# A change to a kernel

A Trainium2 kernel in raw Bass. Each change is traced through the code before it is run; then its result is given, and at the end why.

## The inputs

From the reference program:

~~~python
D_MODEL = 1024
BATCH = 1
SEQ = 256
DEPTH = 2
GRID_W = 64
CTX_LEN = 256
D_SSM = 512
SSM_GROUP = 16
N_SSM_GROUPS = D_SSM // SSM_GROUP
SSM_STATE = 64
D_CONV = 512
CONV_WIDTH = 31
CONV_PAD = CONV_WIDTH // 2
D_MIX = D_SSM + D_CONV
D_IN = D_SSM + 2 * D_CONV
D_FF = 2816
N_EXPERTS = 8
TOP_K = 2
D_FF_EXPERT = 2816
N_MOD = 6
EPS = 1e-6
DT_MIN = 1e-3
DT_MAX = 1e-1
kernel_name = "hybrid_s5_conformer_moe_dit"
~~~

The reference program's inputs, by name, type and shape:

~~~text
x: float32 [1, 256, 1024]
c: float32 [1, 1024]
ctx: float32 [1, 256, 1024]
c_ctx: float32 [1024]
w_ada: float32 [2, 1024, 6144]
b_ada: float32 [2, 6144]
g_pre_mix: float32 [2, 1024]
g_post_mix: float32 [2, 1024]
g_pre_ffn: float32 [2, 1024]
g_post_ffn: float32 [2, 1024]
w_in: float32 [2, 1024, 1536]
ssm_lam_re: float32 [2, 2, 32, 64]
ssm_lam_im: float32 [2, 2, 32, 64]
ssm_log_dt: float32 [2, 2, 32]
ssm_b_re: float32 [2, 2, 32, 64, 16]
ssm_b_im: float32 [2, 2, 32, 64, 16]
ssm_c_re: float32 [2, 2, 32, 16, 64]
ssm_c_im: float32 [2, 2, 32, 16, 64]
ssm_d: float32 [2, 512]
ssm_w_glu: float32 [2, 512, 512]
ssm_b_glu: float32 [2, 512]
conv_w: float32 [2, 31, 512]
conv_b: float32 [2, 512]
conv_ln_g: float32 [2, 512]
conv_ln_b: float32 [2, 512]
w_out: float32 [2, 1024, 1024]
ffn_w_gate: float32 [1, 1024, 2816]
ffn_w_up: float32 [1, 1024, 2816]
ffn_w_down: float32 [1, 2816, 1024]
moe_w_router: float32 [1, 1024, 8]
moe_b_router: float32 [1, 8]
moe_w_gate: float32 [1, 8, 1024, 2816]
moe_w_up: float32 [1, 8, 1024, 2816]
moe_w_down: float32 [1, 8, 2816, 1024]
~~~

## The kernel

This version passes the check below. Parts that the changes do not touch are left out, as marked.

~~~python
from contextlib import ExitStack
import concourse.bass as bass
from concourse import mybir
ALU = mybir.AluOpType
ACT = mybir.ActivationFunctionType
AX_X = mybir.AxisListType.X
F32 = mybir.dt.float32
I32 = mybir.dt.int32
U32 = mybir.dt.uint32
P = 128
HP = 64
TWO_PI = 6.283185307179586
# ... lines 13 to 18 left out
def hybrid_backbone(nc, x, c, ctx_in, c_ctx, w_ada, b_ada, g_pre_mix, g_post_mix, g_pre_ffn, g_post_ffn, w_in,
# ... lines 20 to 22 left out
    _, S, D = x.shape
    T = 2 * S
    L = w_ada.shape[0]
    KC = D // P
# ... lines 27 to 34 left out
    CW = conv_w.shape[1]
    PAD = CW // 2
    FF = ffn_gate.shape[2]
    FN = FF // P
# ... lines 39 to 42 left out
    LAT = slice(S, T)
    ALL = slice(0, T)
    assert (S, D, L, DS, G, NS, GH, FN) == (256, 1024, 2, 512, 32, 64, 16, 22) and FE == FF
    with ExitStack() as stack:
        sems = {}
        def sem(name):
            if name not in sems:
                sems[name] = stack.enter_context(nc.semaphore(name))
            return sems[name]
# ... lines 52 to 61 left out
        ps = stack.enter_context(nc.psum_tensor("ps", [P, 8, 512], F32))
# ... lines 63 to 88 left out
        HALF = (slice(0, S), LAT)
# ... lines 90 to 104 left out
        TP = P // 4
# ... lines 106 to 133 left out
        before = sb("before", [P, P])
# ... lines 135 to 145 left out
        a1 = sb("a1", [P, 2, 64])
# ... lines 147 to 234 left out
        def cols(w, a, b, at=0):
            return at, w.shape[0] // P, b - a, w[:, a:b].rearrange("(k p) n -> p k n", p=P)
        FU = FN // 2
        FH = KC // 2
        Sums = view(0, [2, 4, FH, P], "j s k m")
        one_at = view(4096, [33], "x")
        Tsum = view(15872, [3, FH, 2, P], "n k i t")
        B_of = aT[:].rearrange("p k (h i t) -> p k i h t", i=2, h=2)
        def T_of(n):
            return B_of[:, 0:FH, :, 1, :] if n == 3 else Tsum[:, {1: 0, 2: 1, 4: 2}[n]]
# ... lines 245 to 250 left out
        down_T = {n: v.rearrange("p (k h t) -> p k h t", k=2, h=2) for n, v in
                  ((1, std[:]), (2, rstd[:]), (3, dg[:].rearrange("p a x -> p (a x)")), (4, sg[:, 0, :]))}
        y_half = lambda p, j, s: in_tiles(aT[:, 4 * j + 2 * p:4 * j + 2 * p + 2, :])[:, :, s]
        down_sq = [v.rearrange("p (m h t) -> p m h t", m=2, h=2) for v in
                   (work[:, 17408:17920], work[:, 17920:18432], work[:, 18432:18944], sg[:, 1, :],
                    work[:, 15872:16384], work[:, 16384:16896], work[:, 16896:17408], sg[:, 0, :])]
        h_sq = lambda k, s: by_half(hid[:, k, :])[:, 1 - s]
# ... lines 258 to 269 stand in the diff
            if p == 0:
                return 14 * FU + 7 * g + DOWN.index(n) + 1
            if n in (2, 4):
                return 14 * FU + 12 * NG + (2 if n == 2 else 4)
            return 14 * FU + 7 * NG + 5 * g + DOWN.index(n) + 1
        def down_summed(p, g, j):
            return 8 * FU + 8 * (NG * p + g) + j
        def down_combined(p, j):
            return 14 * FU + 7 * p + j
        def down_copied(p, j):
            return 4 * FU + 6 * p + j
# ... lines 281 to 288 left out
        steps, used, at = [], [], {}
        def add_block(l, u, b):
            at["ada", l, u, b] = len(steps)
            steps.append([(0, 2, NU, w_ada[l, 2 * P * b:2 * P * b + 2 * P, NU * u:NU * u + NU]
                           .rearrange("(k p) n -> p k n", p=P))])
            summed = [i for i in SUMMED if SUMMED[i] == (l, u, b)]
            used.append(("ada_part", summed_before(summed[0] + 1)) if summed else
                        ("ada_done", BLOCKS * UNITS.index((l, u)) + b + 1))
# ... lines 297 to 302 left out
        for l in range(L):
            at["in", l] = len(steps)
            steps += [[cols(w_in[l], 512 * i, 512 * i + 512)] for i in range(3)]
            used += [("u_done", 4 * l + 4), ("vg_done", MC * l + MC), ("vg_done", MC * l + MC)]
# ... lines 307 to 311 left out
            at["glu", l] = len(steps)
            steps += [[cols(w_glu[l], 0, DS)]]
            used += [(f"glu_done{l}", MC)]
            at["out", l] = len(steps)
            steps += [[cols(w_out[l], 512 * i, 512 * i + 512)] for i in range(2)]
            used += [("y_done5", 3 + i) if l else ("y_done1", 4 * i + 4 + KC) for i in range(2)]
            if l == 0:
                add_block(*UNITS[3], 0)
                for i in range(FU):
                    if i - 1 in SUMMED:
                        add_block(*SUMMED[i - 1])
# ... lines 323 to 329 stand in the diff
                        steps.append([(1024 * (2 * h + j), nk, 256, ffn_down[0][P * (FU * h + k0):P * (FU * h + k0 + nk),
                                       512 * j + 256 * p:512 * j + 256 * p + 256].rearrange("(k p) n -> p k n", p=P))
                                      for h in range(2) for j in range(2)])
                        used.append(("ffn_p", 14 * FU + 12 * NG + (1, 3, 4)[s] if p else 14 * FU + 14 * s + 14))
        grouped = {at["glu", l]: w_glu[l] for l in range(L)}
        grouped.update({at["out", l] + i: w_out[l][:, 512 * i:512 * i + 512] for l in range(L) for i in range(2)})
        landed = []
        per_slot = [0, 0, 0]
        for n, s in enumerate(steps):
            per_slot[n % 3] += 16 * (len(s) if n not in grouped else MC + (grouped[n].shape[0] > DS))
            landed.append(per_slot[n % 3])
# ... lines 341 to 344 left out
        def weights(n, i=0):
            a, k, w, _ = steps[n][i]
            return slot(n)[:, a:a + k * w].rearrange("p (k w) -> p k w", k=k)
        def sorted_glu(l):
            return slot(at["glu", l])[:, MC * DS:2 * MC * DS].rearrange("p (k w) -> p k w", k=MC)
# ... lines 350 to 426 left out
        for i in range(NI):
            sizes += [rows_per_block(i) * (FE if tiny(i) else 1024)] * blocks_in(i)
            gate_end.append(len(sizes))
# ... lines 430 to 433 left out
            up_end.append(len(sizes))
            n_parts += parts(i)
            turned.append(n_parts)
# ... lines 437 to 442 left out
        ARENA = KC * T + 4 * SLOT
        cell = 256
        places, after = [], []
        taken = {"arena": [-1] * (ARENA // cell), "norms": [-1], "Sg": [-1]}
        head = KC * T // cell
        for n, size in enumerate(sizes):
# ... lines 449 to 451 left out
            options = [(max(taken["arena"][head:head + need_cells]), 0, "arena")]
            if size == 2 * D:
                options.append((taken["norms"][0], 1, "norms"))
                if n >= LATE_FROM:
                    options.append((taken["Sg"][0], 2, "Sg"))
            prev, _, where = min(options)
            if where == "arena":
                places.append((where, head * cell))
                taken[where][head:head + need_cells] = [n] * need_cells
                head += need_cells
            else:
                places.append((where, 0))
                taken[where][0] = n
# ... lines 465 to 469 left out
        def wblock(n):
            where, at_ = places[n % n_blocks]
# ... lines 472 to 505 left out
        def _(sp):
            def load(n):
# ... lines 508 to 510 left out
                if n in grouped:
                    src = by_group(grouped[n][0:DS], 0)
                    for k in range(MC):
                        sp.dma_start(weights(n)[:, k, :], src[k // 2, k % 2]).then_inc(sem(f"ring_in{n % 3}"), 16)
# ... lines 515 to 518 left out
                for i, (_, _, _, src) in enumerate(steps[n]):
                    sp.dma_start(weights(n, i), src).then_inc(sem(f"ring_in{n % 3}"), 16)
# ... lines 521 to 541 left out
            for n in range(len(steps)):
# ... lines 543 to 550 left out
                if n == at["down"] + 2:
                    sp.wait_ge(sem("ffn_p"), 14 * FU)
                    load_b(1)
            def experts(ph, by_rank):
# ... lines 555 to 557 left out
                def load(n, src, order):
# ... lines 559 to 561 left out
                    if ph == 0 and after[m] < 0 and places[m][0] != "Sg":
                        at_ = places[m][1] if places[m][0] == "arena" else ARENA
                        if at_ < SLOT:
                            sp.wait_ge(sem("glu_done1"), MC)
                        elif at_ < 4 * SLOT:
                            sp.wait_ge(sem("y_done5"), 3 if at_ < 2 * SLOT else 4)
                    if after[m] >= 0:
                        sp.wait_ge(sem("block_used"), ph * n_blocks + after[m] + 1)
# ... lines 570 to 610 left out
        def _(pool):
# ... lines 612 to 638 left out
            pool.wait_ge(sem("ffn_p"), 14 * FU)
# ... lines 640 to 654 left out
        def _(act):
# ... lines 656 to 673 left out
            for k in range(KC):
                act.wait_ge(sem("x_turned"), k + 1)
                act.activation(hT[:, k, :], ps[:, 3 + k % 4, :], ACT.Copy).then_inc(sem("x_copied"), 1)
# ... lines 677 to 683 left out
            def copy_w(l, h, qq, banks):
                n = quarter(l, h, qq)
                for i in range(4):
                    act.wait_ge(sem("w_turned"), 4 * n + i + 1)
                    act.activation(Wst[:, i // 2, i % 2, 4 * qq:4 * qq + 4, :],
                                   ps[:, banks[i], :].rearrange("p (q x) -> p q x", q=4), ACT.Copy).then_inc(sem("w_copied"), 1)
            def spread_b(l, h, qq):
                for i in range(4):
                    d, r_ = i // 2, i % 2
                    b = Bb[:, r_, d, HQ * h + 4 * qq:HQ * h + 4 * qq + 4, :].rearrange("p q (s h) -> p q s h", s=1)
                    act.activation(table(l, h, qq, d)[:, r_].rearrange("p q (s h) -> p q s h", h=GH),
                                   b.broadcast_to([P, 4, CL, GH]), ACT.Copy).then_inc(sem("b_spread"), 1)
            def copy_u(l, i):
# ... lines 697 to 709 left out
                act.activation(dst[HP:P], src[:, 1], ACT.Copy).then_inc(sem(f"u_copied{l}"), 1)
# ... lines 711 to 717 left out
            def exchange(l, m):
                act.wait_ge(sem(f"gated{l}"), MC)
                for a in range(2):
                    to, fr = slice(HP * (1 - a), HP * (1 - a) + HP), slice(HP * a, HP * a + HP)
                    act.activation(exchanged(l, m)[to], apad[fr, m, l:2, PAD:PAD + S], ACT.Copy).then_inc(sem("exchanged"), 1)
# ... lines 723 to 741 left out
            def down_copies(p):
                for j, n in enumerate((1, 5)):
                    act.wait_ge(sem("ffn_p"), down_made(p, n))
                    to = y_half(p, 0, 0) if n == 1 else sq[:, 1, :].rearrange("p (m h t) -> p m h t", m=2, h=2)
                    act.activation(to, down_product(n), ACT.Copy).then_inc(sem("ffn_t"), 1)
            def down_square(p, j):
                h, s, done = ((0, 1, 3), (1, 1, 5), (0, 0, 6), (1, 0, 7))[j]
                act.wait_ge(sem("ffn_c"), down_combined(p, done))
                act.activation(down_sq[4 * p + j], y_half(p, h, s), ACT.Square, scale=D ** -0.5).then_inc(sem("ffn_t"), 1)
            def down_root(s, n):
                i = 5 + 2 * (1 - s) + n
                act.wait_ge(sem("stream_sum"), i)
                act.activation(std[:, HALF[s]], ps[:, 7 if s else 3, HALF[n]], ACT.Sqrt, bias=eps_t[:, 0:1]).then_inc(sem("stream_std"), 1)
# ... lines 755 to 784 left out
            def mixed_square(s, k):
                cs = HALF[s]
                act.wait_ge(*(sem("y_copied1"), KC * s + k + 1) if k < KC - 1 else (sem("y_done1"), KC * s + KC))
                act.activation(mixed_sq[:, k, cs], yE[:, k, cs] if k < KC - 1 else ps[:, k % 4, cs], ACT.Square, scale=D ** -0.5)\
                    .then_inc(sem("mixed_sq"), 1)
            def mixed_root(s):
                act.wait_ge(sem("stream_sum"), 2 * s + 1)
                act.activation(std[:, HALF[s]], ps[:, 6, HALF[s]], ACT.Sqrt, bias=eps_t[:, 0:1]).then_inc(sem("stream_std"), 1)
# ... lines 793 to 797 left out
            def added_root(s):
                act.wait_ge(sem("stream_sum"), 2 * s + 2)
                act.activation(std[:, HALF[s]], ps[:, 5 - s, 0:S], ACT.Sqrt, bias=eps_t[:, 0:1]).then_inc(sem("stream_std"), 1)
# ... lines 801 to 843 left out
            def copy_tokens(i0, i1):
                if i0 == 0:
                    act.wait_ge(sem("k_in1"), 16 * 15 * 4)
                for i in range(i0, i1):
# ... lines 848 to 850 left out
                    act.activation(to, ps[:, 2 + i % 3, :], ACT.Copy).then_inc(sem("htok_copied"), 1)
            def token_norm(tt, made, ready, src, total, total_e, to):
                for h in range(2):
# ... lines 854 to 856 left out
                    act.wait_ge(sem("tok_norm"), made + 1 + 2 * h)
# ... lines 858 to 882 left out
            for l in range(L):
# ... lines 884 to 887 left out
                def copy_t1(i):
# ... lines 889 to 891 left out
                    act.activation(T1[:, :, i, :], ps[:, i, :].rearrange("p (g h) -> p g h", h=GH), ACT.Copy).then_inc(sem("t1_copied"), 1)
                def copy_x(h):
                    for i in range(4):
# ... lines 895 to 902 left out
                        act.activation(o, src, ACT.Copy).then_inc(sem("x_states"), 1)
                def copy_r(h, qq, banks):
                    n = 4 * l + 2 * h + qq
                    for i in range(4):
                        act.wait_ge(sem("r_done"), 4 * n + (4 if n == 4 else 2 * (i // 2) + 2))
                        act.activation(R_of[qq][:, i // 2, i % 2], ps[:, banks[i], :].rearrange("p (q x) -> p q x", q=4),
                                       ACT.Copy).then_inc(sem("r_copied"), 1)
                def copy_yt(h, b):
                    act.wait_ge(sem("y_chunks"), 2 * (2 * l + h) + b + 1)
                    n = 2 if l else 4
                    act.activation(yt.rearrange("p t (q h) -> p q t h", h=GH)[:, n * b:n * b + n],
                                   ps[:, b, 0:P * n].rearrange("p (q t h) -> p q t h", q=n, h=GH), ACT.Copy)\
# ... lines 915 to 997 left out
                if l:
                    copy_tokens(3, 6)
                    act.wait_ge(sem("router_mm"), 1)
                    act.activation(crow, ps[0:1, 7, 0:NE], ACT.Copy).then_inc(sem("crow_copied"), 1)
# ... lines 1002 to 1013 left out
                    act.activation(root_tick[:], eps_t[:], ACT.Sqrt)
                    for tt in range(2):
                        token_norms(tt)
                else:
                    mixed_norms()
                    for b in range(2 * FU):
                        if b >= 2:
# ... lines 1021 to 1027 stand in the diff
                                act.activation(sg[:, i, :], sg[:, i, :], ACT.Silu).then_inc(sem("ffn_silu"), 1)
                    down_norms(lambda: copy_half(0))
            act.wait_ge(sem("top2"), 1)
            act.activation(gw[:, :, 1:2], gw[:, :, 0:1], ACT.Exp).then_inc(sem("gate_exp"), 1)
            def experts(ph):
                b0, t0, i0, p0 = ph * n_blocks, ph * n_parts, ph * NI, ph * NH
                def tokens_in(k, slots, src):
                    return act.activation(xg[:, k, slots], src, ACT.Identity, scale=amp[:, 1, 2, k, 1:2],
                                          bias=modT[:, 1, 3 * KC + k, 1:2])
                for k in range(KC):
                    act.wait_ge(sem("gathered"), 2 * KC * ph + 4 * (k // 4) + 4)
                    at_ = (HP + TP) * (k % 4)
                    tokens_in(k, FIRST, ps[:, 4 - 2 * (k // 4), at_:at_ + HP + TP]).then_inc(sem("moved"), 1)
                if ph == 0:
                    act.wait_ge(sem("gain_rows"), 1)
                    act.activation(arow.rearrange("p (b n) -> p b n", b=2), ps[:, 6:8, :], ACT.Copy).then_inc(sem("arow_copied"), 1)
# ... lines 1044 to 1047 left out
                def copy_gates():
                    for i in range(4):
                        act.wait_ge(sem("gates_turned"), 4 * ph + i + 1)
                        act.activation(Gt[:, 4 * (i // 2):4 * (i // 2) + 4, P * (i % 2):P * (i % 2) + P],
                                       ps[:, G_BANK[i % 2], :].rearrange("p (r s) -> p r s", r=4), ACT.Copy).then_inc(sem("moved"), 1)
                    act.wait_ge(sem("moved"), MOVED * ph + MOVED)
                    for q in range(4):
                        act.activation(GtT[TP * q:TP * q + TP], Gt[P - TP:P, NH, :], ACT.Copy)
                def copy_turned(i, j):
# ... lines 1057 to 1061 left out
                    act.activation(to[:, :, 0:rows],
                                   ps[:, 4, 0:P * nt].rearrange("p (t s) -> p t s", t=nt)[:, :, 0:rows],
                                   ACT.Copy).then_inc(sem("h_copied"), 1)
                def copy_y(p):
# ... lines 1066 to 1069 left out
                    if r < NW:
                        for g in range(2):
                            act.activation(yH[:, 512 * g:512 * g + 512], ps[:, 5 + g, :], ACT.Copy).then_inc(sem(f"y_ready{g}"), 1)
                        return
                    for q in range(2):
                        act.activation(yX[TP * (r - NW):TP * (r - NW) + TP, 256 * q:256 * q + 256],
                                       ps[TP * q:TP * q + TP, 6, 0:256], ACT.Copy)
                    for g in range(2):
                        act.activation(yH[HP * g:HP * g + HP, 512 * g:512 * g + 512], ps[HP * g:HP * g + HP, 5, :], ACT.Copy)\
                            .then_inc(sem(f"y_ready{g}"), 1)
                def copy_alone():
                    act.wait_ge(sem("block_used"), b0 + down_end[NI - 1])
                    act.wait_ge(sem("spread"), SPREADS * ph + 4 * (NH - 1))
                    for g in range(2):
                        for q in (2 * g, 2 * g + 1):
                            act.activation(yX[TP * (LAST - NW):TP * (LAST - NW) + TP, 256 * q:256 * q + 256],
                                           ps[TP * q:TP * q + TP, 6, 0:256], ACT.Copy)
                        act.activation(yD[HP * g:HP * g + HP, 512 * g:512 * g + 512], ps[HP * g:HP * g + HP, 5, :], ACT.Copy)\
                            .then_inc(sem(f"y_ready{g}"), 1)
                for i in range(NI):
# ... lines 1090 to 1098 left out
                    for rows, at_, to, n in hidden(i):
                        last = act.activation(hs[rows, to:to + n], ps[rows, 0:2, :].rearrange("p b n -> p (b n)")[:, at_:at_ + n],
# ... lines 1101 to 1111 left out
                act.activation(yT[0:HP], ps[0:HP, 7, 0:256], ACT.Copy).then_inc(sem("y_ready0"), 1)
# ... lines 1113 to 1132 left out
        def _(pe):
            def mm(o, lhs, rhs, start=True, stop=True):
                return pe.matmul(o, lhs, rhs, start=start, stop=stop)
# ... lines 1136 to 1235 left out
            def project_tokens(w_at, lhs, ready):
                for tt in range(2):
                    tok = slice(S + P * tt, S + P * tt + P)
                    for h in range(2):
# ... lines 1240 to 1243 left out
                        w = weights(w_at + h)
                        for j, k in enumerate((*range(MC, KC), *range(MC))):
# ... lines 1246 to 1252 left out
                            last = mm(ps[:, 4 + 2 * tt + h, :], lhs(k, tok), w[:, k, :], j == 0, j == KC - 1)
# ... lines 1254 to 1256 left out
            def modulation(n, b, bank):
# ... lines 1258 to 1260 left out
                else:
                    step_in(n)
                    w = weights(n)
                w = w.rearrange("p k (m j r) -> p k j m r", j=4, r=32)
                for i in range(2):
                    for j in range(4):
                        last = mm(ps[32 * j:32 * j + 32, bank, :], sc[:, 2 * b + i, :], w[:, i, j],
                                  b == 0 and i == 0, b == BLOCKS - 1 and i == 1)
                last.then_inc(sem("ada_done"), 1)
            def summed_modulation(bank, blocks, count):
                pe.wait_ge(sem("ada_part"), summed_before(blocks[-1] + 1))
                for s in range(2):
                    v = mod_sum[s].rearrange("p a i (m j r) -> p j (a i) m r", j=4, r=32)
                    for j in range(4):
                        last = mm(ps[32 * j:32 * j + 32, bank, :], one_at[:, 1 - s:33 - s], v[:, j],
# ... lines 1276 to 1278 left out
            modulation(at["ada", 0, 0, 0], 0, 7)
            norm()
            for b in range(1, BLOCKS):
                modulation(at["ada", 0, 0, b] if b < BLOCKS - 1 else None, b, 7)
# ... lines 1283 to 1287 left out
            def conv(l, m, k0=0, k1=CW):
# ... lines 1289 to 1294 left out
                for s in range(k0, k1):
# ... lines 1296 to 1308 left out
                    if s in placed.get((l, m), ()):
                        layer, u, b = placed[l, m][s]
                        modulation(at["ada", layer, u, b], b, ADA_BANK[layer, u])
            def mixed_sum(s):
                cs = HALF[s]
# ... lines 1314 to 1317 left out
            def added_sum(s):
                for k in range(KC):
                    pe.wait_ge(sem("added_sq"), KC * s + k + 1)
                    last = mm(ps[:, 5 - s, 0:S], ones[:], added_sq[:, k, HALF[s]], k == 0, k == KC - 1)
                last.then_inc(sem("stream_sum"), 1)
            def project_streams(rhs, ready):
                w_at = at["out", 0]
                for s in range(2):
                    for m in range(KC):
                        if s == 0 and m % 4 == 0:
                            step_in(w_at + m // 4)
                        if s or m >= 4:
                            pe.wait_ge(sem("y_copied1"), KC * s + m - 3)
                        w = weights(w_at + m // 4)
                        for j, k in enumerate((*range(MC, KC), *range(MC))):
                            if s == 0 and m == 0:
                                ready(k)
                            last = mm(ps[:, m % 4, HALF[s]], w[:, k, P * (m % 4):P * (m % 4) + P], rhs(k, HALF[s]), j == 0, j == KC - 1)
                        last.then_inc(sem("y_done1"), 1)
                        if s and m == 0:
                            mixed_sum(0)
                        if s and m == 4:
# ... lines 1340 to 1370 stand in the diff
                    make(b, 6, lambda k: s2[:, k, :], lambda k: T_of(2)[:, k])
                    make(b, 3, lambda k: s4[:, k, :], lambda k: B_of[:, FH + k, :, 1, :])
                    make(b, 7, lambda k: s3[:, k, :], lambda k: T_of(3)[:, k])
                    make(b, 4, lambda k: a2[:, FH + k, :], lambda k: T_of(4)[:, k])
                    if b == 2 * BLOCKS:
                        summed_modulation(7, range(1, BLOCKS), BLOCKS - 1)
                    if b == 2 * (SECOND + BLOCKS):
                        pe.wait_ge(sem("mod"), 4)
                        summed_modulation(7, range(SECOND, SECOND + BLOCKS), BLOCKS)
            def down_sum(s):
                o = ps[:, 7 if s else 3, HALF[0]].rearrange("p (h t) -> p h t", h=2)
# ... lines 1382 to 1384 left out
                pe.wait_ge(sem("ffn_t"), down_copied(1, 4 if s else 6))
# ... lines 1386 to 1388 left out
            def next_sum(s, k):
                pe.wait_ge(sem("added_sq"), KC * (3 - s) + k + 1)
                last = mm(ps[:, 7 if s else 3, HALF[1]].rearrange("p (h t) -> p h t", h=2), ones[:], h_sq(k, s), k == 0, k == KC - 1)
                if k == KC - 1:
                    last.then_inc(sem("stream_sum"), 1)
            def strassen_down():
                def bank_free(p, n):
                    if n in (1, 5):
                        pe.wait_ge(sem("ffn_t"), down_copied(0, (n + 3) // 4) if p else 4 * FU - 1 + n // 5)
                    else:
                        pe.wait_ge(sem("ffn_c"), down_combined(0, {6: 1, 3: 2, 7: 4, 2: 6, 4: 7}[n]) if p else
                                   14 * FU - 7 + {2: 1, 6: 2, 3: 3, 7: 5, 4: 7}[n])
                def part(n, k, m, lhs, rhs):
                    return mm(down_product(n)[:, m], lhs, rhs, k == 0 and m == 0, k == FU - 1 and m == 1)
                def blocks(p, s):
                    a11, a21, a12, a22 = [weights(at["down"] + 3 * p + s, i) for i in range(4)]
                    return a11, a12, a21, a22
                for p in range(2):
                    for g, (s, k0, nk) in enumerate(GROUPS):
                        if g == 0 or GROUPS[g - 1][0] != s:
                            step_in(at["down"] + 3 * p + s)
                        a11, a12, a21, a22 = blocks(p, s)
                        r0 = k0 - ROWS[s][0]
                        def make(n, lhs, rhs):
                            if g == 0:
                                bank_free(p, n)
                            for i in range(nk):
                                for m in range(2):
                                    last = part(n, k0 + i, m, lhs(i)[:, P * m:P * m + P], rhs(i))
                            last.then_inc(sem("ffn_p"), 1)
# ... lines 1419 to 1426 left out
                        make(3, lambda i: inner[:, 3, i, :], lambda i: by_half(hid[:, FU + k0 + i, :])[:, 1])
                        pe.wait_ge(sem("ffn_s"), down_summed(p, g, 7))
                        make(7, lambda i: inner[:, 2, i, :], lambda i: down_T[3][:, i])
                        if p == 0:
                            make(2, lambda i: a12[:, r0 + i, :], lambda i: by_half(hid[:, FU + k0 + i, :])[:, 0])
# ... lines 1432 to 1435 left out
                def second(s, between=lambda k: None):
                    a12, (r0, n) = blocks(1, s)[1], ROWS[s]
                    for k in range(r0, r0 + n):
                        for m in range(2):
                            last = part(2, k, m, a12[:, k - r0, P * m:P * m + P], by_half(hid[:, FU + k, :])[:, 0])
                        if k == FU - 1:
                            last.then_inc(sem("ffn_p"), 1)
                        between(k)
                def fourth(s):
# ... lines 1445 to 1448 left out
                    last.then_inc(sem("ffn_p"), 1)
# ... lines 1450 to 1463 left out
            for l in range(L):
                lat = LAT if l else ALL
                n0 = 4 * l
                n_in = at["in", l]
                def project_u(i):
                    w = weights(n_in)
# ... lines 1470 to 1474 left out
                def project_half(i, between=lambda k: None):
                    w, half, pair_ = weights(n_in), 1 - i // 2, i % 2
# ... lines 1477 to 1496 left out
                def project_vg(m, parts=(0, 1)):
                    for i in parts:
# ... lines 1499 to 1501 left out
                        w = weights(n_in + 1 + i)
# ... lines 1503 to 1561 left out
                def over_tiles(name, count, bank):
                    pe.wait_ge(sem(name), count)
                    mm(ps[:, bank, lat], ones[:], rstd[:, lat]).then_inc(sem("ln_sum"), 1)
# ... lines 1565 to 1681 left out
            def experts(ph):
# ... lines 1683 to 1692 left out
                for k in range(KC):
                    at_ = (HP + TP) * (k % 4)
# ... lines 1695 to 1732 left out
                def project_in(n, i, bank, between):
                    r, w = items[i][0], width(i)
                    def last_slots(n, d):
                        lhs = [xg[:, 2 * d + j, SLOT0[r] + HP:SLOT0[r + 1]] for j in range(2)]
# ... lines 1737 to 1741 left out
                    if tiny(i):
                        for k in range(KC):
# ... lines 1744 to 1747 left out
                            lhs = xg[:, k, SLOT0[r]:SLOT0[r + 1]]
                            for c in range(NC):
                                for g in range(CHUNK[c][1] // 256):
                                    at_ = 1024 * c + 256 * g
# ... lines 1752 to 1757 left out
                    for d in range(KC // 2):
# ... lines 1759 to 1762 left out
                        for j in range(2):
                            k = 2 * d + j
                            if heavy(i):
                                lhs = xg[:, k, P * r:P * r + P]
# ... lines 1767 to 1774 left out
                            else:
                                lhs = xg[:, k, SLOT0[r]:SLOT0[r] + HP]
# ... lines 1777 to 1786 left out
                def project_out(n, i, at=0, to=None, between=lambda d: None):
# ... lines 1788 to 1800 left out
                    for d in range(at, to or blocks):
                        pe.wait_ge(block_in(n), landed_at(n))
                        b = wblock(n)
                        for j in range(2):
# ... lines 1805 to 1813 left out
                            for g in range(2):
# ... lines 1815 to 1820 left out
                                else:
                                    at_ = HP * (1 - g)
# ... lines 1823 to 1907 left out
        def _(dve):
# ... lines 1909 to 1938 left out
            for l in range(L):
                for b, k in ((1, 0), (2, 1)):
                    src = ps[:, b, 256 * (b - 1):256 * (b - 1) + MC * L * CW].rearrange("p (m k) -> p m k", m=MC)
                    taken = slice(l * CW + k, (l + 1) * CW, 2)
                    dve.tensor_copy(cwT[:, 0:MT + 1 - k, taken], src[:, 0:MT + 1 - k, taken]).then_inc(sem("par"), 1)
# ... lines 1944 to 2137 left out
            def down_norm(s, n):
                dve.wait_ge(sem("stream_std"), 5 + 2 * (1 - s) + n)
# ... lines 2140 to 2160 left out
            def mixed_copy(s, m):
# ... lines 2162 to 2165 left out
                dve.tensor_copy(yE[:, m, cs], ps[:, m % 4, cs]).then_inc(sem("y_copied1"), 1)
# ... lines 2167 to 2176 left out
            def stream_norm(n, s):
                dve.wait_ge(sem("stream_std"), 2 * s + n)
                link(dve.reciprocal(rstd[:, HALF[s]], std[:, HALF[s]]))
            def mixed_add(s, k0, k1):
                cs, scaled = HALF[s], []
                dve.wait_ge(sem("y_copied1"), KC * s + KC)
# ... lines 2183 to 2195 left out
            def recur(l, h, within=None, after=None):
# ... lines 2197 to 2251 left out
                for d in range(2):
                    for r in range(2):
                        for i in range(2):
                            g = gpre[:, d, r if i == 0 else 1 - r].rearrange("p q (i b) -> p q i b", i=1)[:, :, :, bs].broadcast_to(shape)
                            k = aw[:, i, l, d, qs].rearrange("p q (i b) -> p q i b", b=1).broadcast_to(shape)
                            made = mark(tt_(prods[2 * r + i], g, k, ALU.mult))
# ... lines 2258 to 2270 left out
            for l in range(L):
# ... lines 2272 to 2313 left out
                def own_taps(k0, k1):
                    if k0 == 0:
                        dve.wait_ge(sem(f"gated{l}"), MC)
                    for k in range(k0, k1):
                        w = cwT[:, MT, l * CW + k:l * CW + k + 1]
                        for i in range(2) if l == 0 else (1 - k % 2,):
# ... lines 2320 to 2329 left out
                            tapped.append(mark(ins))
                    if k1 == CW:
                        if l:
                            need(tapped[-1])
                            tapped.append(mark(tt_(aT[:, MC + MT, LAT], aT[:, MC + MT, LAT], aT[:, 2, 0:S], ALU.add)))
# ... lines 2335 to 2338 left out
                def after():
# ... lines 2340 to 2345 left out
                recur(l, 1, within=within, after=after)
# ... lines 2347 to 2379 left out
                if l:
# ... lines 2381 to 2387 left out
                    def new_tokens(tt, made):
# ... lines 2389 to 2391 left out
                        need(made)
# ... lines 2393 to 2427 left out
                else:
# ... lines 2429 to 2447 left out
                    def weight_sums(b):
                        n, j = at["ffn", b // 2], b % 2
                        if j == 0:
                            dve.wait_ge(sem(f"ring_in{n % 3}"), landed[n])
                        if b >= 2:
                            dve.wait_ge(sem("ffn_p"), made(b - 2, 7))
                        a11, a12 = [weights(n, 2 * j)[:, FH * h:FH * h + FH, :] for h in range(2)]
                        a21, a22 = [weights(n, 2 * j + 1)[:, FH * h:FH * h + FH, :] for h in range(2)]
                        o = [Sums[:, j, i] for i in range(4)]
                        tt_(o[0], a21, a22, ALU.add).then_inc(sem("ffn_s"), 1)
                        tt_(o[2], a11, a21, ALU.subtract).then_inc(sem("ffn_s"), 1)
                        dve.wait_ge(sem("ffn_s"), 4 * b + 1)
                        tt_(o[1], o[0], a11, ALU.subtract).then_inc(sem("ffn_s"), 1)
                        dve.wait_ge(sem("ffn_s"), 4 * b + 3)
                        tt_(o[3], a12, o[1], ALU.subtract).then_inc(sem("ffn_s"), 1)
                    def combine(b, out, a, of, after=0, product_of=None):
                        if product_of:
                            dve.wait_ge(sem("ffn_p"), made(b, product_of))
                        if after:
                            dve.wait_ge(sem("ffn_c"), 7 * b + after)
                        tt_(out, a, of, ALU.add).then_inc(sem("ffn_c"), 1)
                    def down_blocks(p, g):
                        s, k0, nk = GROUPS[g]
                        n, r0 = at["down"] + 3 * p + s, k0 - ROWS[s][0]
                        a11, a21, a12, a22 = [weights(n, i)[:, r0:r0 + nk, :] for i in range(4)]
                        b11, b21 = [in_tiles(hid[:, FU * h + k0:FU * h + k0 + nk, :])[:, :, 0] for h in range(2)]
                        b12, b22 = [in_tiles(hid[:, FU * h + k0:FU * h + k0 + nk, :])[:, :, 1] for h in range(2)]
                        return n, nk, (a11, a12, a21, a22), (b11, b12, b21, b22)
                    def buffer_free(p, g, n):
                        if p or g:
                            dve.wait_ge(sem("ffn_p"), down_made(p, n, g - 1) if g else down_made(0, n))
# ... lines 2479 to 2516 left out
                    def combine_down(p, j):
                        y11, y12, y21, y22 = y_half(p, 0, 0), y_half(p, 0, 1), y_half(p, 1, 0), y_half(p, 1, 1)
                        sum1, p5 = [sq[:, i, :].rearrange("p (m h t) -> p m h t", m=2, h=2) for i in range(2)]
                        out, a, of, product_of, copied, after = (
                            (sum1, down_product(6), y11, 6, 1, 0), (y12, down_product(3), p5, 3, 2, 0), (y12, y12, sum1, 0, 0, 2),
                            (sum1, down_product(7), sum1, 7, 0, 3), (y22, p5, sum1, 0, 0, 4),
                            (y11, down_product(2), y11, 2, 0, 0), (y21, down_product(4), sum1, 4, 0, 4))[j - 1]
                        if product_of:
                            dve.wait_ge(sem("ffn_p"), down_made(p, product_of))
                        if copied:
                            dve.wait_ge(sem("ffn_t"), down_copied(p, copied))
                        if after:
                            dve.wait_ge(sem("ffn_c"), down_combined(p, after))
                        tt_(out, a, of, ALU.add).then_inc(sem("ffn_c"), 1)
                    def add_squares(p, s):
                        j = 0 if s else 2
                        dve.wait_ge(sem("ffn_t"), down_copied(p, 3 + j if p else 4 + j))
# ... lines 2534 to 2541 left out
                    first, second = [[B_of[:, FH * j:FH * j + FH, :, h, :] for h in range(2)] for j in range(2)]
                    dve.wait_ge(sem("a_ready2"), KC + FH)
# ... lines 2544 to 2551 left out
                    def weigh(i, first, last):
                        l, u, blk = SUMMED[i]
                        n, before_ = at["ada", l, u, blk], summed_before(i)
                        if first == 0:
# ... lines 2556 to 2559 left out
                            if i == SECOND:
                                dve.wait_ge(sem("ada_done"), BLOCKS * (UNITS.index((1, 0)) + 1))
                        for x in range(first, last):
                            k, s, q = x // 8, x // 4 % 2, x % 4
                            o = mod_sum[s][:, q]
                            w = weights(n)[:, k, 512 * q:512 * q + 512].rearrange("p (i t) -> p i t", i=2)
# ... lines 2566 to 2571 left out
                    for b in range(2 * FU):
# ... lines 2573 to 2575 left out
                        if b + 1 < 2 * FU:
# ... lines 2577 to 2583 left out
                            modulate(1, 0, 7, rowsT)
                        if b == 2 * (SECOND + BLOCKS) + 2:
                            modulate(1, 1, 7, rowsT)
                        if i and j == 0:
                            dve.wait_ge(sem("hid_ready"), 2 * i)
                        first, second = (hid[:, i, :], hid[:, FU + i, :]) if j else (sg[:, 0, :], sg[:, 1, :])
                        c11, c12 = [by_half(first)[:, :, h] for h in range(2)]
# ... lines 2591 to 2615 stand in the diff
                            tt_(second, second, sg[:, 1, :], ALU.mult).then_inc(sem("hid_ready"), 1)
                        if late_part:
                            weigh(i, 2, 5)
                        if full_part:
                            weigh(i, 13, PIECES)
                    dve.wait_ge(sem("hid_ready"), FN)
                    fourth_sum(0, 0)
# ... lines 2623 to 2838 left out
def kernel(**inputs):
# ... lines 2840 to 2845 left out
    for name in _INS:
        a = _np.ascontiguousarray(inputs[name])
        arrays[f"in_{name}_dram"] = a
        args.append(nc.dram_tensor(f"in_{name}_dram", a.shape, _mybir.dt.from_np(a.dtype), kind="ExternalInput").ap())
    for i, (shape, dtype) in enumerate(_OUTS):
        dt = _mybir.dt.from_np(_np.dtype(dtype))
        args.append(nc.dram_tensor(f"out_{i}_dram", shape, dt, kind="ExternalOutput").ap())
# ... lines 2853 to 2856 left out
~~~

## The check

Each version is built for the chip and then run in the instruction-level simulator with its race detector on. The run must end, and the outputs must be finite and agree with the reference within bounds. A version can fail by a data race, a semaphore race, a deadlock, NaN or inf, wrong values, a read of memory that it has not written, or a refusal by the build. The simulator fills memory that was never written with NaN and refuses most reads of bytes that still belong to an earlier tile.

## Change 1, to the kernel above

~~~diff
--- before.py
+++ after.py
@@ -258,12 +258,19 @@
         tok = lambda s, h: slice(S * h + P * s, S * h + P * s + P)
         PRODUCTS = (1, 2, 5, 6, 3, 7, 4)
         DOWN = (1, 5, 6, 3, 7, 2, 4)
-        def product(n):
-            return ps[:, PRODUCTS.index(n), 0:256].rearrange("p (i t) -> p i t", i=2)
+        EARLY = 3
+        def product(b, n):
+            bank, cols = PRODUCTS.index(n), HALF[0]
+            if bank < 2 and 0 < b < EARLY:
+                bank, cols = bank + 2 * b - 2, HALF[1]
+            return ps[:, bank, cols].rearrange("p (i t) -> p i t", i=2)
         def carried(b, n):
             return sq[:, b % 2, 256 * n:256 * n + 256].rearrange("p (i t) -> p i t", i=2)
         def made(b, n):
-            return 7 * b + PRODUCTS.index(n) + 1
+            at_ = PRODUCTS.index(n)
+            if b < EARLY:
+                return 2 * b + at_ + 1 if at_ < 2 else 2 * EARLY + 5 * b + at_ - 1
+            return 7 * b + at_ + 1
         def down_product(n):
             return ps[:, PRODUCTS.index(n), :].rearrange("p (m h t) -> p m h t", m=2, h=2)
         def down_made(p, n, g=NG - 1):
@@ -323,7 +330,7 @@
                     at["ffn", i] = len(steps)
                     steps.append([cols(w, FF // 2 * h + P * i, FF // 2 * h + P * i + P, 2048 * j + 1024 * h)
                                   for j, w in enumerate((ffn_gate[0], ffn_up[0])) for h in range(2)])
-                    used.append(("ffn_p", 14 * i + 14))
+                    used.append(("ffn_p", made(2 * i + 1, PRODUCTS[-1])))
                 at["down"] = len(steps)
                 for p in range(2):
                     for s, (k0, nk) in enumerate(ROWS):
@@ -1021,7 +1028,7 @@
                             act.wait_ge(sem("ffn_c"), 7 * b - 7)
                         for i, n in enumerate((1, 5)):
                             act.wait_ge(sem("ffn_p"), made(b, n))
-                            act.activation(carried(b, i), product(n), ACT.Copy).then_inc(sem("ffn_t"), 1)
+                            act.activation(carried(b, i), product(b, n), ACT.Copy).then_inc(sem("ffn_t"), 1)
                         if b % 2 == 0:
                             for i, n in enumerate((4, 7)):
                                 act.wait_ge(sem("ffn_c"), 7 * b + n)
@@ -1340,31 +1347,38 @@
                             added_sum(0)
             def strassen_in():
                 def make(b, n, lhs, rhs):
-                    if b == 0 and n < 3:
-                        pe.wait_ge(sem("y_copied1"), KC + (5 if n == 1 else 6))
+                    if b < EARLY and n < 3:
+                        pe.wait_ge(sem("y_copied1"), KC + 4 + n + 2 * max(b - 1, 0))
                     if b == 0 and n == 3:
                         pe.wait_ge(sem("stream_std"), 4)
                     if b == 0 and n >= 4:
                         pe.wait_ge(sem("ffn_tokens"), {5: 1, 6: 2, 7: 3, 4: 4}[n])
-                    if b:
+                    if b >= EARLY or b and n >= 3:
                         taken = {2: 1, 6: 2, 3: 3, 7: 5, 4: 7}
                         pe.wait_ge(*(sem("ffn_c"), 7 * b - 7 + taken[n]) if n in taken else
                                    (sem("ffn_t"), 2 * b - 2 + (1, 5).index(n) + 1))
                     for k in range(FH):
                         if b == 0 and n <= 2:
                             pe.wait_ge(sem("a_ready2"), (k if n == 1 else FH + k) + 1)
-                        last = mm(product(n), lhs(k), rhs(k), k == 0, k == FH - 1)
+                        last = mm(product(b, n), lhs(k), rhs(k), k == 0, k == FH - 1)
                     last.then_inc(sem("ffn_p"), 1)
-                for b in range(2 * FU):
+                def first_products(b):
                     i, j = b // 2, b % 2
                     if j == 0:
                         step_in(at["ffn", i])
-                    a1, a2 = weights(at["ffn", i], 2 * j), weights(at["ffn", i], 2 * j + 1)
-                    s1, s2, s3, s4 = [Sums[:, j, n] for n in range(4)]
+                    a1 = weights(at["ffn", i], 2 * j)
                     make(b, 1, lambda k: a1[:, k, :], lambda k: B_of[:, k, :, 0, :])
                     make(b, 2, lambda k: a1[:, FH + k, :], lambda k: B_of[:, FH + k, :, 0, :])
-                    if b == 0:
-                        added_sum(1)
+                first_products(0)
+                added_sum(1)
+                for b in range(1, EARLY):
+                    first_products(b)
+                for b in range(2 * FU):
+                    i, j = b // 2, b % 2
+                    if b >= EARLY:
+                        first_products(b)
+                    a2 = weights(at["ffn", i], 2 * j + 1)
+                    s1, s2, s3, s4 = [Sums[:, j, n] for n in range(4)]
                     pe.wait_ge(sem("ffn_s"), 4 * b + 1)
                     make(b, 5, lambda k: s1[:, k, :], lambda k: T_of(1)[:, k])
                     pe.wait_ge(sem("ffn_s"), 4 * b + 4)
@@ -2591,25 +2605,25 @@
                         c21, c22 = [by_half(second)[:, :, h] for h in range(2)]
                         sum1, p5 = carried(b, 0), carried(b, 1)
                         dve.wait_ge(sem("ffn_t"), 2 * b + 1)
-                        combine(b, c11, product(2), sum1, product_of=2)
+                        combine(b, c11, product(b, 2), sum1, product_of=2)
                         if full_part:
                             weigh(i, 5, 9)
-                        combine(b, sum1, product(6), sum1, after=1, product_of=6)
+                        combine(b, sum1, product(b, 6), sum1, after=1, product_of=6)
                         if full_part:
                             weigh(i, 9, 11)
                         dve.wait_ge(sem("ffn_t"), 2 * b + 2)
-                        combine(b, c12, product(3), p5, product_of=3)
+                        combine(b, c12, product(b, 3), p5, product_of=3)
                         combine(b, c12, c12, sum1, after=3)
                         if late_part:
                             weigh(i, 0, 2)
                         if full_part:
                             weigh(i, 11, 13)
-                        combine(b, sum1, product(7), sum1, after=4, product_of=7)
+                        combine(b, sum1, product(b, 7), sum1, after=4, product_of=7)
                         if j:
                             dve.wait_ge(sem("ffn_silu"), 2 * i + 1)
                             tt_(first, first, sg[:, 0, :], ALU.mult).then_inc(sem("hid_ready"), 1)
                         combine(b, c22, p5, sum1, after=5)
-                        combine(b, c21, product(4), sum1, product_of=4)
+                        combine(b, c21, product(b, 4), sum1, product_of=4)
                         if j:
                             dve.wait_ge(sem("ffn_silu"), 2 * i + 2)
                             dve.wait_ge(sem("ffn_c"), 7 * b + 7)
~~~

### Trace

1. The diff, hunk by hunk.
 - Hunk 1: `EARLY = 3`. `product(b, n)` moves products 1 and 2 of blocks 1 and 2 to `bank + 2*b - 2` with columns `HALF[1]`. `made` is renumbered on semaphore `ffn_p`.
 - Hunk 2: the ring-slot release of each ffn step uses `made(2*i+1, 4)`.
 - Hunk 3: the ScalarE copy reads `product(b, n)`.
 - Hunk 4: TensorE issues products 1 and 2 of blocks 0, 1, 2 ahead of the rest. Their wait becomes `y_copied1 >= KC + 4 + n + 2*max(b-1, 0)`.
 - Hunk 5: the VectorE combines read `product(b, n)`.

2. Numbering of `ffn_p`. PRODUCTS is (1,2,5,6,3,7,4).
 - Firsts: b=0 gives 1, 2; b=1 gives 3, 4; b=2 gives 5, 6.
 - The other five: `6 + 5b + at_ - 1` gives 7..11 for b=0, 12..16 for b=1 and 17..21 for b=2.
 - b=3 starts at 22, which is `7*3+0+1`. The last block b=21 ends at 154 = 14*FU with FU=11.
 - TensorE issue order is 1(0), 2(0), `added_sum(1)`, 1(1), 2(1), 1(2), 2(2), then five each. `added_sum` increments `stream_sum`, not `ffn_p`. Order and numbers agree, and the `down_made` bases stay right.

3. Slot release. For i=0 the old value was 14 and the new one is `made(1,4)` = 6+5+6-1 = 16, the last product of block 1. For i=1, `made(3,4)` = 28 = 14*1+14. Both are sound. `weight_sums(2)` waits for `made(0,7)` = 10, the product that reads `s3` last among the Sums; 5, 6 and 3 precede it at 7, 8, 9. Sound.

4. Could the early issue deadlock? `first_products(2)` needs `step_in(at["ffn", 1])`, a load into a ring slot. The occupant three steps earlier is either an out step or an ada block, and neither release is a product of block 0 or 1 in the printed `used` entries. The exact placement of that ada block's modulation lies in omitted lines. The `y_copied1` waits reach 13, 14 for b=0 and b=1, and 15, 16 for b=2. Sixteen copies exist, made before the stream is squared and summed. No cycle shows.

5. Placement of the results. b=0: product 1 in bank 0 columns 0:256, product 2 in bank 1 columns 0:256. b=1: banks 0 and 1, columns 256:512. b=2: banks 2 and 3, columns 256:512. From b=3 back to banks 0 and 1, columns 0:256. Bytes do not overlap among those of blocks 0, 1 and 2. Accumulation: block 1's `start` clears bank 0's written-bits, but block 0's four matmuls are complete, and the Trainium skill's PSUM page says that only bits are cleared and the data stays. No group is open across another group in one bank, so sums are right.

6. Reuse by bytes. Product 1 of b=3 writes bank 0 columns 0:256 and waits `ffn_t >= 2*3-2+1` = 5, the copy of product 1 of b=2, which follows the b=0 copy on ScalarE. Product 2 of b=3 waits `ffn_c >= 14+1`. Byte reuse is closed.

7. Bank sharing in time. Does any engine read one half of a bank while TensorE writes the other? The PSUM page states that two engines on the same bank and 32-partition quadrant collide even at disjoint columns. All products cover 128 partitions, so all four quadrants are shared.
 - b=1 product 1 writes bank 0. Its only wait is `y_copied1 >= 13`, already met by product 1 of b=0. The ScalarE copy `carried(0, 0) <- product(0, 1)` reads bank 0 after `ffn_p >= 1`. Nothing orders that read against the b=1 write.
 - The ScalarE loop follows `mixed_norms()`. The root for stream half 1 depends on `added_sum(1)`, so the copy comes after `added_sum(1)`, as the b=1 write does. The same holds for VectorE reading `product(0, 2)` in bank 1 after `ffn_t >= 1`, against product 2 of b=1.

8. Might these be kept apart by speed alone? TensorE may be through bank 0 before ScalarE finishes the Sqrt. So the b=2 pair needs a look.
 - Product 1 of b=2 sits in bank 2, upper half. ScalarE copies it after `ffn_c >= 7` and `ffn_p >= 5`, right after its copy of product 5 of b=1, which raises `ffn_t` to 4.
 - TensorE writes product 5 of b=2 into bank 2, lower half, after `ffn_s >= 9` and `ffn_t >= 2*2-2+2` = 4. The same increment releases the write and leaves ScalarE free to start the read. No wait places one before the other.
 - Product 6 of b=2 writes bank 3 lower half after `ffn_c >= 9`, while VectorE reads `product(2, 2)` in bank 3 upper half after `ffn_t >= 5`. The combine that reads it would raise `ffn_c` to 15, which product 6 does not wait for.

9. Is the bank the unit that the surrounding code respects? In `project_streams`, s=1 m=0 writes bank 0 columns 256:512 and waits `y_copied1 >= 5`, the copy of s=0 m=4 in bank 0 columns 0:256. The bytes differ, so that wait serves only the bank. Likewise product 1 of b=0, in columns 0:256, waits for copy 13, which read bank 0 columns 256:512. `added_sum` takes bank `5 - s` per half. Before the change every product had its own bank, and the write into it waited for its reader; that protection goes for blocks 1 and 2.

10. Remaining places. All operands stay fp32 PSUM reads by ScalarE and VectorE. `a1` inside `first_products` and `a2` in the main loop use the same step and indices as before. `Sums` waits are unchanged. No SBUF space is added.

11. Weighing. Numbers, bytes and slot releases come out consistent, so wrong values and a hang look unlikely. The unordered pairs in one PSUM bank, TensorE against ScalarE in banks 0 and 2 and TensorE against VectorE in banks 1 and 3, are met from block 1 on. The forecast is a bank conflict reported as a race. The remaining doubt is whether the check compares whole banks or only bytes.

Verdict before the run: it fails with a data race (chance of passing: 22 in 100).

### Result

The version failed with a data race.

~~~text
PsumBankConflict: PSUM bank conflict (core 0): Activation READ(ps) and the earlier PE WRITE(ps) both use PSUM bank 0, partitions 0-31, and nothing orders them: the earlier instruction is PE instruction #1156 and engine Activation is only synchronized with PE instructions through #1152.
Prior Instruction I-6259 :  PE Matmult out=[dt.float32@ps_set+256:[[4096, 128], [1, 256]]] in=[dt.float32@arena_set+17920:[[20480, 128], [1, 256]], dt.float32@arena_set+2432:[[20480, 128], [1, 128]]] start_tensor_calc=False stop_tensor_calc=True tile_size=(128, 128) tile_position=(0, 0)  update:S[ffn_p]++1
Current Instruction I-3598 : ACT Activation wait:S[ffn_p]>=1 out=[dt.float32@norms_set:[[2048, 128], [1, 256]]] in=[dt.float32@ps_set:[[4096, 128], [1, 256]], 0, 1, 0] func=ActivationFunctionType.Copy  update:S[ffn_t]++1
~~~

## Trying a fix

Steps 7 and 8 found it. PE write I-6259 is block 1's product 1 at `ps_set+256`; Activation I-3598 reads block 0's, waiting only `ffn_p >= 1`. Readers in banks 0 and 1 need counts 3 and 4; block 2's products 5 and 6 must await `ffn_t` 5, `ffn_c` 15.

~~~diff
--- before.py
+++ after.py
@@ -1028,5 +1028,5 @@
                             act.wait_ge(sem("ffn_c"), 7 * b - 7)
                         for i, n in enumerate((1, 5)):
-                            act.wait_ge(sem("ffn_p"), made(b, n))
+                            act.wait_ge(sem("ffn_p"), made(max(b, 1) if n == 1 else b, n))
                             act.activation(carried(b, i), product(b, n), ACT.Copy).then_inc(sem("ffn_t"), 1)
                         if b % 2 == 0:
@@ -1358,4 +1358,6 @@
                         pe.wait_ge(*(sem("ffn_c"), 7 * b - 7 + taken[n]) if n in taken else
                                    (sem("ffn_t"), 2 * b - 2 + (1, 5).index(n) + 1))
+                    if b == EARLY - 1 and n in (5, 6):
+                        pe.wait_ge(*(sem("ffn_t"), 2 * b + 1) if n == 5 else (sem("ffn_c"), 7 * b + 1))
                     for k in range(FH):
                         if b == 0 and n <= 2:
@@ -2477,5 +2479,5 @@
                     def combine(b, out, a, of, after=0, product_of=None):
                         if product_of:
-                            dve.wait_ge(sem("ffn_p"), made(b, product_of))
+                            dve.wait_ge(sem("ffn_p"), made(max(b, 1) if product_of == 2 else b, product_of))
                         if after:
                             dve.wait_ge(sem("ffn_c"), 7 * b + after)
~~~

Block 0's readers now follow block 1's writes in banks 0 and 1; the writes of block 3 already wait for all those readers. In banks 2 and 3 the lower-half writes of block 2 follow the reads of the upper halves. No added wait depends on a product issued after it, so no cycle shows. The left-out VectorE lines before block 2's first combine are the remaining risk, a small one. Chance of passing: 85 in 100.

The patched version passed the check.

The run confirms that the patched program ends within bounds and shows neither a race nor a deadlock; it was not run on a chip. The patch cures the fault: reads and writes sharing a bank are now ordered. The early issue stays. Block 0's copy of product 1 and combine of product 2 now wait for the same products of block 1, and block 2's products 5 and 6 wait for reads. The waits for banks 2 and 3 were not tested alone.

## Why change 1 failed

The rule is bank and quadrant rather than bytes; it comes from the Trainium skill's PSUM page and the message. That page says an overlap on trn2 raises `PSUM_COLLISION` and mostly corrupts the read, so the results on a chip are at risk whenever the two accesses coincide. Before the change each product had its own bank, and the next write into it waited for the earlier reader.

The trace in hindsight. The forecast was right. Step 7 decided it, naming the reported pair. The counts in steps 8 and 9 recompute correctly. Step 4 overreaches with "made before the stream is squared": `mixed_square` at k = 7 reads PSUM after `y_done1`, so it does not need the sixteenth copy. For stream half 0, `mixed_add` waits for eight copies, and `added_sum(0)` is issued after m = 4 of half 1, before the last products are made; `mixed_add(1)` waits for all sixteen. Step 4 also rests on omitted lines for the ada block's modulation. Its finding of no cycle holds all the same: the patched version keeps the issue order and slot releases, has more waits, and ran to the end. Step 8's second fault, in banks 2 and 3, was not reported by the first run; the patched version orders those pairs too. The result settles step 11's doubt: the check compares banks.

To carry over. When a matmul result moves into a PSUM bank that holds another result, list every ScalarE or VectorE access to that bank that shares a 32-partition quadrant with it, whatever its columns. Find the wait or chain of waits that orders each one against the new write and against the later writes into that bank and quadrant.
